# A change to a kernel

A Trainium2 kernel in Tile for eight cores. Each change is traced through the code before it is run; then its result is given, and at the end why.

## The inputs

From the reference program:

~~~python
D_MODEL = 2048
BATCH = 1
SEQ = 512
DEPTH = 1
D_MIX = D_MODEL
M_WIDTH = D_MIX // 2
M_HEADS = 4
M_HEAD_V = M_WIDTH // M_HEADS
M_HEAD_QK = M_HEAD_V // 2
M_CONV = 4
M_CHUNK = 64
S5_CH = D_MIX - M_WIDTH
S5_GROUP_CH = 16
S5_GROUPS = S5_CH // S5_GROUP_CH
S5_STATE = 64
D_FF = 5504
F_CONV = 3
EPS = 1e-6
C_XM = M_WIDTH
C_V = M_WIDTH
C_O = M_WIDTH
C_I = M_HEADS
C_F = M_HEADS
C_U = S5_CH
IN_COLS = C_XM + C_V + C_O + C_I + C_F + C_U
SPLITS = (C_XM, C_XM + C_V, C_XM + C_V + C_O, C_XM + C_V + C_O + C_I, C_XM + C_V + C_O + C_I + C_F)
kernel_name = "hybrid_mlstm_s5_convffn"
f32 = jnp.float32
_first_inputs = setup_float32
_narrow_inputs = setup_float32
~~~

The reference program's inputs, by name, type and shape, before any split over the cores:

~~~text
x: bfloat16 [1, 512, 2048]
norm_mix_g: bfloat16 [1, 2048]
w_in: bfloat16 [1, 2048, 4104]
m_conv_w: bfloat16 [1, 4, 1024]
m_conv_b: bfloat16 [1, 1024]
w_q: bfloat16 [1, 4, 256, 128]
w_k: bfloat16 [1, 4, 256, 128]
m_i_bias: bfloat16 [1, 4]
m_f_bias: bfloat16 [1, 4]
m_head_g: bfloat16 [1, 1024]
m_skip: bfloat16 [1, 1024]
s5_a_re: bfloat16 [1, 64, 64]
s5_a_im: bfloat16 [1, 64, 64]
s5_log_dt: bfloat16 [1, 64]
s5_b_re: bfloat16 [1, 64, 64, 16]
s5_b_im: bfloat16 [1, 64, 64, 16]
s5_c_re: bfloat16 [1, 64, 16, 64]
s5_c_im: bfloat16 [1, 64, 16, 64]
s5_d: bfloat16 [1, 1024]
s5_w_glu: bfloat16 [1, 1024, 1024]
s5_b_glu: bfloat16 [1, 1024]
w_out: bfloat16 [1, 2048, 2048]
norm_ffn_g: bfloat16 [1, 2048]
w_gate: bfloat16 [1, 2048, 5504]
w_val: bfloat16 [1, 2048, 5504]
f_conv_w: bfloat16 [1, 3, 5504]
f_conv_b: bfloat16 [1, 5504]
w_down: bfloat16 [1, 5504, 2048]
norm_final_g: bfloat16 [2048]
~~~

## The kernel

This version passes the check below. Parts that the changes do not touch are left out, as marked.

~~~python
import math
import concourse.bass as bass
from concourse import mybir
G8 = [list(range(8))]
AF = mybir.ActivationFunctionType
OP = mybir.AluOpType
BF = mybir.dt.bfloat16
F32 = mybir.dt.float32
I32 = mybir.dt.int32
EIGHT = ("core_a", "core_b", "hbm")
HEAD = ("core_a", "core_b")
NH = 2
TH = 256
KC = 8
NCH = TH // KC
FJ = 5
# ... lines 17 to 47 left out
def kernel(tc, ins, outs):
    nc = tc.nc
    out = outs[0]
    V, S, PL, PE, SY = nc.vector, nc.scalar, nc.gpsimd, nc.tensor, nc.sync
# ... lines 52 to 55 left out
    es = ExitStack()
    with es:
        cp = es.enter_context(tc.sbuf_pool(name="cp", bufs=1))
# ... lines 59 to 63 left out
        def T(shape, dt, name, tag=None):
            return cp.tile(shape, dt, name=name, tag=tag or name)
        def W(shape, dt, name, bufs=1):
            return wk.tile(shape, dt, name=name, bufs=bufs)
        def L(shape, dt, name, bufs=2):
            return late[0].tile(shape, dt, name=name, bufs=bufs)
        def accum(name="A"):
            return pA.tile([128, 512], F32, name="A")
        def mix(name="M"):
            return pM.tile([128, 512], F32, name="M")
# ... lines 74 to 77 left out
        def gather(dst, src, stream, pat="R p f -> S p R f"):
            with tc.collective(replica_groups=G8, shared_outs=[dst], sems=1, stream=stream) as cc:
                (r,) = cc.sems
                inc = cc.remote_dma_broadcast_einops(dst, src, remote_sem=r, repeat=pat)
                cc.wait_inc(r, inc, acquire=[dst])
        are = T([128, 4], BF, "are")
# ... lines 84 to 89 left out
        SY.dma_start(out=xt_tok[0], in_=xv[0])
        S.dma_start(out=are[:], in_=ins["s5_a_re"][0].rearrange("(q g) p -> (g p) q", g=2))
        SY.dma_start(out=xt_tok[1], in_=xv[1])
        S.dma_start(out=aim[:], in_=ins["s5_a_im"][0].rearrange("(q g) p -> (g p) q", g=2))
        for g in range(2):
            S.dma_start(out=ldt[g * 64:g * 64 + 64, :], in_=dview[g:g + 1, :].partition_broadcast(64))
        NR = 56
        NA = 16
        NB = 27
        prmb = T([NB - NA, 128], BF, "prmb")
        prmc = T([NR - NB, 128], BF, "prmc")
# ... lines 101 to 109 left out
        wux = T([128, 16, 384], BF, "wux")
        wu = wux[:].rearrange("p k f -> p (k f)")[:, 0:2048].rearrange("p (k f) -> p k f", k=16)
        wxm = wux[:].rearrange("p k f -> p (k f)")[:, 2048:6144].rearrange("p (k f) -> p k f", k=16)
        SY.dma_start(out=prma[0:16, :], in_=ins["norm_mix_g"][0].rearrange("(k p) -> k p", p=128))
        SY.dma_start(out=wu, in_=wiv[:, :, bass.ds(own * 128 + 3080, 128)])
        SY.dma_start(out=bre[:], in_=ins["s5_b_re"][0].rearrange("(q g) p c -> (g p) q c", g=2))
        SY.dma_start(out=bim[:], in_=ins["s5_b_im"][0].rearrange("(q g) p c -> (g p) q c", g=2))
        SY.dma_start(out=cre[:], in_=ins["s5_c_re"][0].rearrange("g c p -> (g c) p"))
        SY.dma_start(out=cim[:], in_=ins["s5_c_im"][0].rearrange("g c p -> (g c) p"))
        SY.dma_start(out=wxm, in_=wiv[:, :, bass.ds(hd2 * 256, 256)])
        wv = T([128, 16, 264], BF, "wv")
        SY.dma_start(out=wv[:, :, 0:256], in_=wiv[:, :, bass.ds(hd2 * 256 + 1024, 256)])
        SY.dma_start(out=wv[:, :, 256:264], in_=wiv[:, :, 3072:3080])
        ifb = T([128, 2], BF, "ifb")
        def late_params():
            def prm(r0, n, src, w=128):
                SY.dma_start(out=prmc[r0 - NB:r0 - NB + n, 0:w], in_=src)
            prm(27, 1, ins["m_head_g"][:, :])
            prm(28, 1, ins["m_skip"][:, :])
            prm(29, 1, ins["s5_b_glu"][:, :])
            prm(30, 2, ins["norm_ffn_g"][0].rearrange("(k p) -> k p", p=128))
            for t in range(3):
                prm(32 + t * 5, 5, ins["f_conv_w"][0, t, 0:640].rearrange("(j p) -> j p", p=128))
            prm(47, 3, ins["f_conv_w"][0][:, 640:688], FR)
            prm(50, 5, ins["f_conv_b"][0, 0:640].rearrange("(j p) -> j p", p=128))
            prm(55, 1, ins["f_conv_b"][:, 640:688], FR)
        SY.dma_start(out=xt_tok[2], in_=xv[2])
        SY.dma_start(out=xt_tok[3], in_=xv[3])
        wqk = T([128, 2, 2, 128], BF, "wqk")
        for i, nm in enumerate(("w_q", "w_k")):
            SY.dma_start(out=wqk[:, i], in_=ins[nm][0, 0].rearrange("(b p) f -> p b f", b=2))
        wo = T([128, 16, 128], BF, "wo")
        SY.dma_start(out=wo[:], in_=wiv[:, :, bass.ds(own * 128 + 2048, 128)])
        wglu = T([128, 8, 128], BF, "wglu")
        SY.dma_start(out=wglu[:], in_=ins["s5_w_glu"][0].rearrange("(k p) f -> p k f", p=128))
        xown = T([128, 4, 256], BF, "xown")
        SY.dma_start(out=xown[:], in_=ins["x"][0].rearrange("(t p) d -> p t d", p=128)[:, :, bass.ds(own * 256, 256)])
        wout = T([128, 16, 256], BF, "wout")
        SY.dma_start(out=wout[:], in_=ins["w_out"][0].rearrange("(k p) f -> p k f", p=128))
        gfr = T([128, 256], BF, "gfr")
        gv = ins["w_gate"][0].rearrange("(k p) f -> p k f", p=128)
        lv = ins["w_val"][0].rearrange("(k p) f -> p k f", p=128)
        dv = ins["w_down"][0].rearrange("(r x) f -> r x f", r=8)
        wg = [T([128, 16, 256], BF, "wga"), None]
        wl = [T([128, 16, 256], BF, "wla"), None]
# ... lines 155 to 157 left out
        def hold(dma, after):
            tc.add_manual_dep(
                dma.ins, after.ins.name,
                mybir.DependencyInfo(mybir.DependencyClass.Sync, mybir.DependencyReason.SCHED_ONLY),
                reason="let the exchange go first")
# ... lines 163 to 173 stand in the diff
            hold(SY.dma_start(out=wc[0][:, :, 0:176], in_=gv[:, :, 512:688]), after)
            hold(SY.dma_start(out=wc[0][:, :, 240:416], in_=lv[:, :, 512:688]), after)
            PL.tensor_copy(wc[0][:, :, 192:240], wc[0][:, :, 368:416])
        def load_down(r0, n, tag, after):
            w = T([128, n, FJ, 256], BF, f"wd{r0}", tag)
            for i in range(n):
                wd[r0 + i] = w[:, i]
                hold(SY.dma_start(out=w[:, i], in_=dv[r0 + i, 0:640].rearrange("(j p) f -> p j f", p=128)), after)
        def load_down_r(after):
            wdr[0] = T([FR, 8, 256], BF, "wdr", "wo")
            hold(SY.dma_start(out=wdr[0][:], in_=dv[:, 640:688].rearrange("r p f -> p r f")), after)
            hold(SY.dma_start(out=gfr[:], in_=ins["norm_final_g"].rearrange("(o f) -> o f", o=1).partition_broadcast(128)), after)
        idb = T([128, 128], BF, "idb")
        PL.memset(idb[:], 1.0)
        PL.affine_select(idb[:], idb[:], pattern=[[-1, 128]], compare_op=OP.is_equal, fill=0.0, base=0, channel_multiplier=1)
        idf = T([128, 128], F32, "idf")
        PL.memset(idf[:], 1.0)
        PL.affine_select(idf[:], idf[:], pattern=[[-1, 128]], compare_op=OP.is_equal, fill=0.0, base=0, channel_multiplier=1)
        triu = T([128, 128], F32, "triu")
        PL.memset(triu[:], 1.0)
        PL.affine_select(triu[:], triu[:], pattern=[[1, 128]], compare_op=OP.is_ge, fill=0.0, base=0, channel_multiplier=-1)
        onf = T([128, 128], F32, "onf")
        V.memset(onf[:], 1.0)
        onb = T([128, 128], BF, "onb")
        V.memset(onb[:], 1.0)
# ... lines 199 to 207 left out
        PL.iota(mi[:, 0:9], pattern=[[1, 9]], base=0, channel_multiplier=0)
        PL.iota(mi[:, 9:74], pattern=[[8, 65]], base=-8, channel_multiplier=0)
        PL.dma_start(out=prmb[0:8, :], in_=ins["m_conv_w"][:, :, :].flatten().rearrange("(r p) -> r p", p=128))
        PL.dma_start(out=prmb[8:10, :], in_=ins["m_conv_b"][0].rearrange("(i p) -> i p", i=2))
        PL.dma_start(out=prmb[10:11, :], in_=ins["s5_d"][:, :])
        for i, nm in enumerate(("m_i_bias", "m_f_bias")):
            PL.dma_start(out=ifb[:, i:i + 1], in_=ins[nm][:, :].partition_broadcast(128))
        PL.memset(prmc[:], 0.0)
        pca = T([128, NA], F32, "pca")
        pcb = T([128, NB - NA], F32, "pcb")
        pcc = T([128, NR - NB], F32, "pcc")
        def params(src, dst):
            n = src.shape[0]
            pp = tps()
            PE.transpose(pp[:, 0:n], src[:], idb[0:n, 0:n])
            V.tensor_copy(dst[:], pp[:, 0:n])
        def cols(i, n, P=128):
            t, o = (pca, 0) if i < NA else (pcb, NA) if i < NB else (pcc, NB)
            return t[0:P, i - o:i - o + n]
        def col(i, P=128):
            return cols(i, 1, P)
        stat = T([128, 4, 2], F32, "stat")
# ... lines 230 to 237 stand in the diff
                    for k in range(4):
                        PE.transpose(pv[:, k, t * 128:t * 128 + 128], xt_tok[2 * h + t][:, (kk * 4 + k) * 128:(kk * 4 + k + 1) * 128], idb[:])
                for k in range(4):
                    d = kk * 4 + k
                    if k % 2:
# ... lines 243 to 253 stand in the diff
                ms = W([128, 1], F32, "ms")
                V.tensor_tensor(ms[:], stat[:, t, 0:1], stat[:, t, 1:2], op=OP.add)
# ... lines 256 to 263 stand in the diff
        CA = T([128, KC, 2, 4, 32], BF, "CA")
        rho0 = T([128, 2, 4, NCH + 1], F32, "rho0")
        trig = T([128, 2, 4, NP], F32, "trig")
        sctx = ExitStack()
        st = sctx.enter_context(tc.sbuf_pool(name="st", bufs=1))
        Es = [st.tile([128, KC, 2, 4, 2, 16], BF, name="E")]
        V.memset(Es[0][:], 0.0)
        V.memset(Kt[:], 0.0)
        CT = st.tile([128, 2, 4, 2, 16], BF, name="CT")
        V.memset(CT[:], 0.0)
        V.memset(CA[:], 0.0)
        def X(shape, dt, name):
            return st.tile(shape, dt, name=name)
        def s5_a():
            dt_ = X([128, 4], F32, "dt_")
            S.activation(dt_[:], ldt[:], AF.Exp)
# ... lines 280 to 292 left out
            prod = T([128, 2, 4, NP], F32, "prod", "mG")
            V.tensor_tensor(prod[:, 1], bc(xt[:].unsqueeze(2), [128, 4, NP]), bc(mf[:].unsqueeze(1), [128, 4, NP]), op=OP.mult)
            V.tensor_scalar(prod[:, 0], prod[:, 1], 0.25, None, op0=OP.add)
            rnd = T([128, 2, 4, NP], F32, "rnd", "sG")
# ... lines 297 to 313 left out
            P = X([128, 2, 4, 9], F32, "P")
# ... lines 315 to 350 left out
        def s5_b(P, F):
            E = Es[0]
            def fj(r):
                return bc(F[:, r].rearrange("p q j -> p j q").unsqueeze(3), [128, KC, 4, 16])
            def bb(b):
                return bc(b[:].unsqueeze(1), [128, KC, 4, 16])
            for eng, ri, (b1, b2), op in ((V, 0, (bre, bim), OP.subtract), (PL, 1, (bim, bre), OP.add)):
                e1 = T([128, KC, 4, 16], F32, f"e1{ri}", f"hx{2 * ri}")
                e2 = T([128, KC, 4, 16], F32, f"e2{ri}", f"hx{2 * ri + 1}")
                eng.tensor_tensor(e1[:], fj(0), bb(b1), op=OP.mult)
                eng.tensor_tensor(e2[:], fj(1), bb(b2), op=OP.mult)
# ... lines 362 to 367 stand in the diff
                for j in range(4):
                    for ri in range(2):
                        PE.transpose(pv[:, j, ri, :], E[:, hh * 4 + j, ri].rearrange("p q g c -> p (q g c)"), idb[:])
                (V.tensor_copy if hh else S.copy)(ET[:, hh * 4:hh * 4 + 4], pv)
        def s5_c(P):
            E = Es[0]
            Cm = X([128, 2, 2, 64], BF, "Cm")
            for ri, c in enumerate((cre, cim)):
                S.copy(Cm[:, ri], bc(c[:].unsqueeze(1), [128, 2, 64]))
            p = tps()
            for ri in range(2):
                PE.transpose(p[:, ri * 128:ri * 128 + 128], Cm[:, ri].rearrange("p g s -> p (g s)"), idb[:])
            pcv = p[:, 0:256].rearrange("p (r q g c) -> p r q g c", r=2, q=4, g=2)
            CTc = X([128, 3, 4, 16], BF, "CTc")
            for g in range(2):
                sl = slice(64 * g, 64 * g + 64)
                V.tensor_copy(CTc[sl, 0:2], pcv[sl, :, :, g, :])
                S.copy(CT[sl, :, :, g, :], CTc[sl, 0:2])
            V.tensor_scalar(CTc[:, 2], CTc[:, 1], -1.0, None, op0=OP.mult)
            CTn = X([128, 4, 2, 16], BF, "CTn")
            S.mul(CTn[:], CT[:, 1], -1.0)
            def pw(r):
                return bc(P[:, r, :, 1:9].rearrange("p q t -> p t q").unsqueeze(3), [128, KC, 4, 16])
            def cc_(r):
                return bc(CTc[:, r].unsqueeze(1), [128, KC, 4, 16])
            CA5 = CA[:].rearrange("p t r q (g c) -> p t r q g c", g=2)
            for eng, ri, (x1, x2) in ((V, 0, (0, 1)), (PL, 1, (2, 0))):
                c1 = T([128, KC, 4, 16], F32, f"c1{ri}", f"hx{2 * ri}")
                c2 = T([128, KC, 4, 16], F32, f"c2{ri}", f"hx{2 * ri + 1}")
                eng.tensor_tensor(c1[:], pw(0), cc_(x1), op=OP.mult)
                eng.tensor_tensor(c2[:], pw(1), cc_(x2), op=OP.mult)
                for g in range(2):
                    sl = slice(64 * g, 64 * g + 64)
                    if ri == 0:
# ... lines 402 to 407 stand in the diff
                    for q in range(4):
                        PE.matmul(
                            pk[32 * q:32 * q + 32, j * 32:j * 32 + 32],
                            E[:, j, ri, q].rearrange("p g c -> p (g c)"),
                            CT[:, 0, q].rearrange("p g c -> p (g c)") if ri == 0 else CTn[:, q].rearrange("p g c -> p (g c)"),
                            start=(ri == 0), stop=(ri == 1), tile_position=(0, 32 * q),
# ... lines 414 to 431 stand in the diff
            for i in range(2):
# ... lines 433 to 440 stand in the diff
                r = rst[:, 2 * h + t:2 * h + t + 1]
                S.mul(gts[h][:, t].rearrange("p a b -> p (a b)"), p[:, 256:264], r)
                S.mul(vv[h][:, t].rearrange("p a b -> p (a b)"), p[:, 0:256], r)
        def proj_o(h):
            p = accum()
            for k in range(16):
                PE.matmul(p[:, 0:TH], wo[:, k, :], xT[h][:, k, :], start=(k == 0), stop=(k == 15))
            to = W([128, TH], F32, "to")
            V.tensor_tensor(to[:], p[:, 0:TH], rsr[h][:], op=OP.mult)
            S.activation(tho[h][:], to[:], AF.Tanh, scale=0.5)
        zin = T([128, 2, 4, NCH + 1], F32, "zin")
        zs = [T([128, 2, 4, NCH + 1], F32, f"zs{h}") for h in range(NH)]
        yg = [T([128, TH], BF, f"yg{h}") for h in range(NH)]
        yG, mG, sG = [None] * 2, [None] * 2, [None] * 2
        def s5(h):
            t1 = W([128, 2, 4, NCH], F32, "zt1")
            t2 = W([128, 2, 4, NCH], F32, "zt2")
            pvs = [mix() for q in range(4)]
            for ri in range(2):
                for s in range(KC):
                    for q in range(4):
                        sl = slice(32 * q, 32 * q + 32)
                        PE.matmul(pvs[q][:, ri * NCH:ri * NCH + NCH], ET[sl, KC - 1 - s, ri, :], uP[h][sl, s, :],
                                  start=(s == 0), stop=(s == KC - 1), tile_position=(32 * q, 0))
            k0 = 9 + NCH * h
            for q in range(4):
                pq = pvs[q][:, 0:2 * NCH].rearrange("p (r k) -> p r k", r=2)
                for tt, cs in ((t1, 0), (t2, 1)):
                    V.tensor_tensor(tt[:, :, q, :], pq, bc(trig[:, cs, q, k0 + 1:k0 + 1 + NCH].unsqueeze(1), [128, 2, NCH]), op=OP.mult)
            V.tensor_tensor(zin[:, 0, :, 1:], t1[:, 0], t2[:, 1], op=OP.add)
            V.tensor_tensor(zin[:, 1, :, 1:], t1[:, 1], t2[:, 0], op=OP.subtract)
            if h == 0:
                V.memset(zin[:, :, :, 0:1], 0.0)
            else:
                V.tensor_copy(zin[:, :, :, 0:1], zs[h - 1][:, :, :, NCH:NCH + 1])
            V.tensor_tensor_scan(
                zs[h][:].rearrange("p r q k -> p (r q k)"), rho0[:].rearrange("p r q k -> p (r q k)"),
                zin[:].rearrange("p r q k -> p (r q k)"), 0.0, op0=OP.mult, op1=OP.add)
            z = zs[h][:, :, :, 0:NCH]
            for tt, cs in ((t1, 0), (t2, 1)):
                V.tensor_tensor(tt[:], z, bc(trig[:, cs, :, k0:k0 + NCH].unsqueeze(1), [128, 2, 4, NCH]), op=OP.mult)
# ... lines 482 to 487 stand in the diff
                PE.matmul(py[:, j * NCH:TH], Kt[:, j, :], uf[:, 0:(KC - j) * NCH], start=(j == 0), stop=False, skip_group_check=True)
            for t in range(KC):
                for ri in range(2):
                    for q in range(4):
                        PE.matmul(py[32 * q:32 * q + 32, t * NCH:t * NCH + NCH], CA[:, t, ri, q, :], sb[:, ri, q, :],
# ... lines 493 to 501 stand in the diff
                V.tensor_scalar(hb[:], col(29), 0.5, None, op0=OP.mult)
            p = accum()
            for r in range(8):
                PE.matmul(p[:, 0:TH], wglu[:, r, :], yG[h][:, r, :], start=(r == 0), stop=(r == 7))
            tg = W([128, TH], F32, "tg")
            S.activation(tg[:], p[:, 0:TH], AF.Tanh, scale=0.5, bias=hb[:])
# ... lines 508 to 524 stand in the diff
        lf = [T([128, 2], F32, f"lf{h}") for h in range(NH)]
        av = [T([128, 2], F32, f"av{h}") for h in range(NH)]
        ab = [T([128, 2], F32, f"ab{h}") for h in range(NH)]
        Am = [T([128, TH], F32, f"Am{h}") for h in range(NH)]
        LS = math.log(128.0 ** -0.5)
        def mlstm_conv(h):
            p = mix()
            for i in range(2):
                for t in range(4):
                    PE.matmul(p[:, i * TH:i * TH + TH], dgw[:, i, t, :], xms[:, i, h * TH + t:h * TH + t + TH], start=(t == 0), stop=(t == 3))
            th = W([128, 2, TH], F32, "cth")
            sx = W([128, 2, TH], F32, "csx")
            for i in range(2):
# ... lines 538 to 543 stand in the diff
                    PE.matmul(p[:, i * TH:i * TH + TH], wqk[:, i, b, :], cc2[h][:, b, :], start=(b == 0), stop=(b == 1))
            S.copy(qk[h][:].rearrange("p a b -> p (a b)"), p[:])
        def mlstm_gates(h):
            gi = W([128, 2, 2], F32, "gi")
            V.tensor_tensor(gi[:], gts[h][:, :, :, bass.ds(head, 1)].squeeze(3), bc(ifb[:].unsqueeze(1), [128, 2, 2]), op=OP.add)
            ii, ff = gi[:, :, 0], gi[:, :, 1]
            af = W([128, 2], F32, "af")
            V.scalar_tensor_tensor(af[:], ff, -1.0, ff, op0=OP.mult, op1=OP.max)
            tf = W([128, 2], F32, "tf")
            S.activation(tf[:], af[:], AF.Tanh, scale=0.5)
            S.activation(tf[:], tf[:], AF.Ln, scale=0.5, bias=half[:])
            V.scalar_tensor_tensor(lf[h][:], ff, 0.0, tf[:], op0=OP.min, op1=OP.add)
            p = mix()
            prev = [lf[g][:, t:t + 1] for g in range(h + 1) for t in range(2)]
            for t in range(2):
                n = 2 * h + t
                PE.matmul(p[:, t:t + 1], triu[:], lf[h][:, t:t + 1], start=True, stop=(n == 0))
                for m in range(n):
                    PE.matmul(p[:, t:t + 1], onf[:], prev[m], start=False, stop=(m == n - 1))
            bs = W([128, 2], F32, "bs")
# ... lines 564 to 574 stand in the diff
            Em = W([128, TH], F32, "Em")
            V.tensor_tensor(Em[:], p[:, TH:2 * TH], Am[h][:], op=OP.add)
# ... lines 577 to 589 stand in the diff
                ps = mix()
                PE.matmul(ps[:, i0:TH], qk[g][:, 1, t * 128:t * 128 + 128], qk[h][:, 0, i0:TH], start=True, stop=True)
# ... lines 592 to 608 stand in the diff
                    PE.matmul(pq[:, t:t + 1], sq[:, i, t * 128:t * 128 + 128], c256[:], start=(i == 0), stop=(i == 2))
# ... lines 610 to 620 stand in the diff
            V.tensor_scalar(skc[:], cc2[h][:].rearrange("p a b -> p (a b)")[:, bass.ds(par * TH, TH)], gsc[:, 1:2], None, op0=OP.mult)
            t1 = W([128, TH], F32, "mt1")
            V.tensor_tensor(t1[:], pn[:, bass.ds(par * TH, TH)], rr[:], op=OP.mult)
            V.scalar_tensor_tensor(t1[:], t1[:], gsc[:, 0:1], skc[:], op0=OP.mult, op1=OP.add)
            mm = T([128, TH], BF, f"mm{h}")
# ... lines 626 to 631 stand in the diff
        x1k = [None] * 4
        xG = [None] * 2
        stG = [T([128, 8, 2], F32, f"stG{h}") for h in range(NH)]
        rsF = [T([128, TH], BF, f"rsF{h}") for h in range(NH)]
        def resid_setup():
            p = tps()
            pv = p.rearrange("p (c t) -> p c t", c=2)
            for t in range(4):
                for c in range(2):
                    PE.transpose(pv[:, c, t * 128:t * 128 + 128], xown[:, t, c * 128:c * 128 + 128], idb[:])
# ... lines 642 to 653 stand in the diff
            xG[h] = T([128, 8, 2, TH], BF, f"xG{h}", f"xT{h}")
            gather(xG[h][:].rearrange("p r c t -> p r (c t)"), xm_[:].rearrange("p c t -> p (c t)"), "x")
            x1[h] = L([128, 2, TH], F32, "x1", 1)
# ... lines 657 to 662 stand in the diff
                    PE.matmul(ps[:, t:t + 1], sq[:, c, t * 128:t * 128 + 128], onb[:, 0:1], start=(c == 0), stop=(c == 1))
# ... lines 664 to 670 stand in the diff
            V.tensor_scalar(sm[:], sm[:], 1.0 / 2048, 1e-6, op0=OP.mult, op1=OP.add)
            PL.tensor_tensor(sm[:], sm[:], mhalf[:, 0:2], op=OP.pow)
            pr = mix()
            for t in range(2):
                dg = W([128, 128], F32, f"dr{t}")
                V.tensor_scalar(dg[:], idf[:], sm[:, t:t + 1], None, op0=OP.mult)
                PE.matmul(pr[:, t * 128:t * 128 + 128], onf[:], dg[:], start=True, stop=True)
            S.copy(rsF[h][:], pr[:, 0:TH])
        def resid_back(h):
            for t in range(2):
                p = mix()
                for c in range(2):
                    PE.transpose(p[:, c * 128:c * 128 + 128], x1[h][:, c, t * 128:t * 128 + 128], idf[:])
                x1k[2 * h + t] = T([128, 256], F32, f"x1k{2 * h + t}", ("cc0", "cc1", "qk0", "qk1")[2 * h + t])
                S.copy(x1k[2 * h + t][:], p[:, 0:256])
        glb = [None] * (FJ + 1)
        hG = [[None] * (FJ + 1) for h in range(NH)]
        HTAG = (("hx0", "hx1", "hx2", "hx3", "ET", "yG"), ("mG", "hx0", "hx1", "hx2", "hx3", "ET"))
        GTAG = ("zs0", "zs1", "zin", "rho0", "Am0", "Am1")
        def ffn(h, j):
            p = accum()
            P = 128 if j < FJ else FR
            if h == 0:
                glb[j] = T([128, 2 + 512], BF, f"glb{j}", GTAG[j])
                PL.memset(glb[j][:, 0:2], 0.0)
            if j < FJ:
                for n in range(2):
                    for k in range(16):
                        w = (wg, wl)[n][j // 2][:, k, (j % 2) * 128:(j % 2) * 128 + 128] if j < 4 else wc[0][:, k, n * 240:n * 240 + 128]
                        last_mm[0] = PE.matmul(p[:, n * TH:n * TH + TH], w, xG[h][:, k // 2, k % 2, :], start=(k == 0), stop=(k == 15))
                pg, pl = p[:, 0:TH], p[:, TH:2 * TH]
                wi = [col(32 + t * 5 + j) for t in range(3)]
                bi = col(50 + j)
            else:
                for k in range(16):
                    last_mm[0] = PE.matmul(p[0:112, 0:TH], wc[0][:, k, 128:240], xG[h][:, k // 2, k % 2, :], start=(k == 0), stop=(k == 15))
                vs = L([FR, TH], F32, "vs")
                S.copy(vs[:], p[64:112, 0:TH])
                pg, pl = p[0:FR, 0:TH], vs[:]
                wi = [col(47 + t, FR) for t in range(3)]
                bi = col(55, FR)
            return p, pg, pl, wi, bi, P
        def ffn_e(h, j, st):
            p, pg, pl, wi, bi, P = st
            g = glb[j]
            o = h * TH
            V.tensor_tensor(g[0:P, 2 + o:2 + o + TH], pg, rsF[h][0:P, :], op=OP.mult)
            a = L([128, TH], F32, "fa")
            S.activation(a[0:P], g[0:P, 2 + o:2 + o + TH], AF.Identity, scale=wi[2], bias=bi)
            V.scalar_tensor_tensor(a[0:P], g[0:P, 1 + o:1 + o + TH], wi[1], a[0:P], op0=OP.mult, op1=OP.add)
            V.scalar_tensor_tensor(a[0:P], g[0:P, o:o + TH], wi[0], a[0:P], op0=OP.mult, op1=OP.add)
            ge = L([128, TH], BF, "ge")
            S.activation(ge[0:P], a[0:P], AF.Gelu_apprx_tanh)
            V.tensor_tensor(ge[0:P], ge[0:P], rsF[h][0:P, :], op=OP.mult)
            hd = L([128, TH], BF, "hid", 3)
            V.tensor_tensor(hd[0:P], ge[0:P], pl, op=OP.mult)
            hG[h][j] = T([128 if j < FJ else FR, 8, TH], BF, f"hG{h}_{j}", HTAG[h][j])
            gather(hG[h][j][:], hd[0:P], "h")
        def down(t):
            h, tl = t // 2, t % 2
            p = accum()
            n = 0
            for j in range(FJ + 1):
                for r in range(8):
                    rhs = wd[r][:, j, :] if j < FJ else wdr[0][:, r, :]
                    PE.matmul(p[:, 0:256], hG[h][j][:, r, tl * 128:tl * 128 + 128], rhs, start=(n == 0), stop=(n == 8 * FJ + 7))
# ... lines 737 to 741 left out
            S.activation(jk[:], x2[:], AF.Square, accum_out=msg[:, 128:129])
# ... lines 743 to 745 left out
            sm = L([128, 1], F32, "osum")
            V.tensor_reduce(sm[:], oG[:, :, 128:129].rearrange("p r o -> p o r"), axis=mybir.AxisListType.X, op=OP.add)
            V.tensor_scalar(sm[:], sm[:], 1.0 / 2048, 1e-6, op0=OP.mult, op1=OP.add)
            PL.tensor_tensor(sm[:], sm[:], mhalf[:, 0:1], op=OP.pow)
# ... lines 750 to 812 stand in the diff
            ffn_e(1, j, ffn(1, j))
        for t in range(2, 4):
            down(t)
~~~

## The check

Each version is built for the chip and then run in the instruction-level simulator with its race detector on. The run must end, and the outputs must be finite and agree with the reference within bounds. A version can fail by a data race, a semaphore race, a deadlock, NaN or inf, wrong values, a read of memory that it has not written, or a refusal by the build. The simulator fills memory that was never written with NaN and refuses most reads of bytes that still belong to an earlier tile. Tile gives a tile its slot at its first write; tiles of one tag take their slots in the order in which the code first writes them, while other ready work may be reordered; a deadlock over slots is found when the kernel is built. The race detector takes semaphore waits and drains, with what follows from them, as order. Queue order serves between TensorE's matmuls and transposes, except in the row-tile case below; on another engine it does not order a compute instruction's write after an earlier compute instruction's read, whatever the distance. It also counts as data races, when nothing orders them, two engines on one PSUM bank and 32-partition quadrant, reads included; two matmuls from different row tiles of one tiling mode into one bank and quadrant; and two Pool instructions in which different Q7 cores both read or both write the same 16 partitions, the cores being counted from each operand's start partition. A wait on an engine's compute instruction covers its earlier compute instructions. Most reads of SBUF or PSUM bytes last written under another tensor's name are refused, padding included.

## Change 1, to the kernel above

~~~diff
--- before.py
+++ after.py
@@ -163,11 +163,11 @@
         def load_ffn_a():
             SY.dma_start(out=wg[0][:], in_=gv[:, :, 0:256])
             SY.dma_start(out=wl[0][:], in_=lv[:, :, 0:256])
-        def load_ffn_b():
+        def load_ffn_b(a0, a1):
             wg[1] = T([128, 16, 256], BF, "wgb", "xtok0")
             wl[1] = T([128, 16, 256], BF, "wlb", "xtok1")
-            SY.dma_start(out=wg[1][:], in_=gv[:, :, 256:512])
-            SY.dma_start(out=wl[1][:], in_=lv[:, :, 256:512])
+            hold(SY.dma_start(out=wg[1][:], in_=gv[:, :, 256:512]), a0)
+            hold(SY.dma_start(out=wl[1][:], in_=lv[:, :, 256:512]), a1)
         def load_ffn_c(after):
             wc[0] = T([128, 16, 416], BF, "wgc", "wux")
             PL.memset(wc[0][:, :, 176:192], 0.0)
@@ -230,8 +230,8 @@
         rst = T([128, 4], F32, "rst")
         xT = [T([128, 16, TH], BF, f"xT{h}") for h in range(NH)]
         rsr = [T([128, TH], F32, f"rsr{h}") for h in range(NH)]
-        def norm_x(h):
-            for kk in range(4):
+        def norm_x(h, kks=range(4)):
+            for kk in kks:
                 p = pM.tile([128, 1024], BF, name="M")
                 pv = p.rearrange("p (k t) -> p k t", k=4)
                 for t in range(2):
@@ -243,11 +243,11 @@
                         S.activation(xT[h][:, d, :], pv[:, k, :], AF.Identity, scale=col(d))
                     else:
                         V.tensor_scalar(xT[h][:, d, :], pv[:, k, :], col(d), None, op0=OP.mult)
-        def stat_x(h):
-            pr = mix()
+        def stat_v(h):
+            dgs = []
             for t in (2 * h, 2 * h + 1):
                 xx = xt_tok[t]
-                jj = T([128, 2, 1024], BF, f"junk{t}", "yG")
+                jj = T([128, 2, 1024], BF, f"junk{t}", "junk")
                 j1, j2 = jj[:, 0], jj[:, 1]
                 S.activation(j1, xx[:, 0:1024], AF.Square, accum_out=stat[:, t, 0:1])
                 V.scalar_tensor_tensor(j2, xx[:, 1024:2048], 1.0, xx[:, 1024:2048], op0=OP.mult, op1=OP.mult, accum_out=stat[:, t, 1:2])
@@ -256,8 +256,13 @@
                 V.tensor_scalar(ms[:], ms[:], 1.0 / 2048, 1e-6, op0=OP.mult, op1=OP.add)
                 PL.tensor_tensor(rst[:, t:t + 1], ms[:], mhalf[:, 0:1], op=OP.pow)
                 dg = W([128, 128], F32, f"dx{t % 2}")
-                V.tensor_scalar(dg[:], idf[:], rst[:, t:t + 1], None, op0=OP.mult)
-                PE.matmul(pr[:, (t % 2) * 128:(t % 2) * 128 + 128], onf[:], dg[:], start=True, stop=True)
+                PL.tensor_scalar(dg[:], idf[:], rst[:, t:t + 1], None, op0=OP.mult)
+                dgs.append(dg)
+            return dgs
+        def stat_p(h, dgs):
+            pr = mix()
+            for t in range(2):
+                PE.matmul(pr[:, t * 128:t * 128 + 128], onf[:], dgs[t][:], start=True, stop=True)
             S.copy(rsr[h][:], pr[:, 0:TH])
         Kt = T([128, KC, 128], BF, "Kt")
         ET = T([128, KC, 2, 128], BF, "ET")
@@ -362,6 +367,8 @@
                 for g in range(2):
                     sl = slice(64 * g, 64 * g + 64)
                     (V if g else eng).tensor_tensor(E[sl, :, ri, :, g, :], e1[sl], e2[sl], op=op)
+        def s5_bt():
+            E = Es[0]
             for hh in range(2):
                 p = tps()
                 pv = p.rearrange("p (j r s) -> p j r s", j=4, r=2)
@@ -402,6 +409,9 @@
                         V.tensor_tensor(CA5[sl, :, 0, :, g, :], c1[sl], c2[sl], op=OP.subtract)
                     else:
                         (V if g else PL).tensor_tensor(CA5[sl, :, 1, :, g, :], c1[sl], c2[sl], op=OP.subtract)
+            return CTn
+        def s5_k(CTn):
+            E = Es[0]
             pk = mix()
             for j in range(KC):
                 for ri in range(2):
@@ -414,18 +424,23 @@
                         )
             for q in range(4):
                 sl = slice(32 * q, 32 * q + 32)
-                V.tensor_copy(Kt[sl, :, sl], pk[sl, 0:256].rearrange("p (j c) -> p j c", j=KC))
+                (V.tensor_copy if q % 2 else S.copy)(Kt[sl, :, sl], pk[sl, 0:256].rearrange("p (j c) -> p j c", j=KC))
         uP = [T([128, KC, NCH], BF, f"uP{h}") for h in range(NH)]
+        def params_late():
+            params(prmc, pcc)
+            V.tensor_scalar(gsc[:], cols(27, 2), 0.5, None, op0=OP.mult)
         xms = T([128, 2, 3 + 512], BF, "xms")
         V.memset(xms[:, :, 0:3], 0.0)
         vv = [T([128, 2, 2, 128], BF, f"vv{h}") for h in range(NH)]
         gts = [T([128, 2, 2, 4], F32, f"gts{h}") for h in range(NH)]
         tho = [T([128, TH], BF, f"tho{h}") for h in range(NH)]
         last_mm = [None]
-        def proj_u(h):
+        def proj_u(h, mid=None):
             p = accum()
             for k in range(16):
                 last_mm[0] = PE.matmul(p[:, 0:TH], wu[:, k, :], xT[h][:, k, :], start=(k == 0), stop=(k == 15))
+            if mid:
+                mid()
             V.tensor_tensor(uP[h][:], p[:, 0:TH].rearrange("p (k s) -> p s k", s=KC), rsr[h][:].rearrange("p (k s) -> p s k", s=KC), op=OP.mult)
         def proj_xm(h):
             p = accum()
@@ -433,8 +448,8 @@
                 for k in range(16):
                     PE.matmul(p[:, i * TH:i * TH + TH], wxm[:, k, i * 128:i * 128 + 128], xT[h][:, k, :], start=(k == 0), stop=(k == 15))
             V.tensor_tensor(xms[:, :, 3 + TH * h:3 + TH * h + TH], p[:].rearrange("p (i t) -> p i t", i=2), bc(rsr[h][:].unsqueeze(1), [128, 2, TH]), op=OP.mult)
-        def proj_v(h):
-            for t in range(2):
+        def proj_v(h, ts=range(2)):
+            for t in ts:
                 p = accum()
                 for k in range(16):
                     last_mm[0] = PE.matmul(p[:, 0:264], xT[h][:, k, t * 128:t * 128 + 128], wv[:, k, :], start=(k == 0), stop=(k == 15))
@@ -482,6 +497,8 @@
             sb = W([128, 2, 4, NCH], BF, "sb")
             V.tensor_tensor(sb[:, 0], t1[:, 0], t2[:, 1], op=OP.subtract)
             V.tensor_tensor(sb[:, 1], t1[:, 1], t2[:, 0], op=OP.add)
+            return sb
+        def s5_y(h, sb):
             py = accum()
             uf = uP[h][:].rearrange("p s k -> p (s k)")
             for j in range(KC):
@@ -493,9 +510,10 @@
                                   start=False, stop=(t == KC - 1 and ri == 1), tile_position=(0, 32 * q), skip_group_check=True)
             y2 = W([128, TH], F32, "y2")
             V.scalar_tensor_tensor(y2[:], uf, col(26), py[:, 0:TH], op0=OP.mult, op1=OP.add)
-            S.activation(yg[h][:], y2[:], AF.Gelu_apprx_tanh)
+            yi = S.activation(yg[h][:], y2[:], AF.Gelu_apprx_tanh)
             yG[h] = T([128, 8, TH], BF, f"yG{h}", "yG")
             gather(yG[h][:], yg[h][:], "y")
+            return yi
         hb = T([128, 1], F32, "hb")
         def glu(h):
             if h == 0:
@@ -508,17 +526,18 @@
             yh = W([128, TH], F32, "yh")
             V.tensor_scalar(yh[:], yg[h][:], 0.5, None, op0=OP.mult)
             sm = T([128, TH], BF, f"sm{h}")
-            V.scalar_tensor_tensor(sm[:].rearrange("p (k s) -> p s k", s=KC), tg[:].rearrange("p (s k) -> p s k", s=KC), 1.0,
+            si = V.scalar_tensor_tensor(sm[:].rearrange("p (k s) -> p s k", s=KC), tg[:].rearrange("p (s k) -> p s k", s=KC), 1.0,
                                    yh[:].rearrange("p (s k) -> p s k", s=KC), op0=OP.add, op1=OP.mult)
             sG[h] = T([128, 8, TH], BF, f"sG{h}", "sG")
             gather(sG[h][:], sm[:], "s")
+            return si
         dgw = T([128, 2, 4, 128], BF, "dgw")
         hcb = T([128, 2], F32, "hcb")
         gsc = T([128, 2], F32, "gsc")
         def mlstm_setup():
             for i in range(2):
                 for t in range(4):
-                    V.tensor_scalar(dgw[:, i, t, :], idb[:], col(16 + 2 * t + i), None, op0=OP.mult)
+                    PL.tensor_scalar(dgw[:, i, t, :], idb[:], col(16 + 2 * t + i), None, op0=OP.mult)
             V.tensor_scalar(hcb[:], cols(24, 2), 0.5, None, op0=OP.mult)
         cc2 = [T([128, 2, TH], BF, f"cc{h}") for h in range(NH)]
         qk = [T([128, 2, TH], BF, f"qk{h}") for h in range(NH)]
@@ -538,6 +557,7 @@
                 S.activation(th[:, i], p[:, i * TH:i * TH + TH], AF.Tanh, scale=0.5, bias=hcb[:, i:i + 1])
                 S.activation(sx[:, i], p[:, i * TH:i * TH + TH], AF.Identity, scale=0.5, bias=hcb[:, i:i + 1])
             V.scalar_tensor_tensor(cc2[h][:], th[:], 1.0, sx[:], op0=OP.add, op1=OP.mult)
+        def mlstm_qk(h):
             p = mix()
             for i in range(2):
                 for b in range(2):
@@ -564,11 +584,17 @@
             V.tensor_copy(bs[:], p[:, 0:2])
             V.tensor_tensor(av[h][:], ii, bs[:], op=OP.subtract)
             V.tensor_scalar(ab[h][:], av[h][:], LS, None, op0=OP.add)
-            p = mix()
+            dgs = {}
             for n, src in enumerate((av[h], bs)):
                 for t in range(2):
-                    dg = W([128, 128], F32, f"dg{n}{t}")
-                    V.tensor_scalar(dg[:], idf[:], src[:, t:t + 1], None, op0=OP.mult)
+                    dgs[n, t] = W([128, 128], F32, f"dg{n}{t}")
+                    (V if n else PL).tensor_scalar(dgs[n, t][:], idf[:], src[:, t:t + 1], None, op0=OP.mult)
+            return dgs
+        def mlstm_gates2(h, dgs):
+            p = mix()
+            for n in range(2):
+                for t in range(2):
+                    dg = dgs[n, t]
                     PE.matmul(p[:, n * TH + t * 128:n * TH + t * 128 + 128], onf[:], dg[:], start=True, stop=True)
             init = 0.0 if h == 0 else Am[h - 1][:, TH - 1:TH]
             V.tensor_tensor_scan(Am[h][:], zer[:], p[:, 0:TH], init, op0=OP.max, op1=OP.max)
@@ -577,13 +603,12 @@
             S.activation(Em[:], Em[:], AF.Exp, scale=-1.0)
             return Em
         def mlstm_attn(h, Em):
-            pn, pd = mix(), mix()
             njt = 2 * h + 2
             prs = []
             for jt in range(njt):
                 g, t = jt // 2, jt % 2
                 i0 = max(0, jt * 128 - h * TH)
-                w = W([128, TH], BF, "wexp")
+                w = W([128, TH], BF, "wexp", 2)
                 S.activation(w[:, i0:TH], Am[h][:, i0:TH], AF.Exp, scale=-1.0, bias=ab[g][:, t:t + 1])
                 if g == h:
                     PL.affine_select(w[:, i0:i0 + 128], w[:, i0:i0 + 128], pattern=[[1, 128]], compare_op=OP.is_ge, fill=0.0, base=0, channel_multiplier=-1)
@@ -592,17 +617,21 @@
                 st_ = wk.tile([128, TH], BF, name="sT", bufs=4)
                 V.tensor_tensor(st_[:, i0:TH], ps[:, i0:TH], w[:, i0:TH], op=OP.mult)
                 prs.append((st_, g, t, i0))
+                if jt % 2:
+                    yield
+            pd, pn = mix(), mix()
+            for n, (st_, g, t, i0) in enumerate(prs):
+                PE.matmul(pd[:, i0:TH], onb[:], st_[:, i0:TH], start=(n == 0), stop=(n == njt - 1), skip_group_check=True)
             for vt in range(2):
                 for n, (st_, g, t, i0) in enumerate(prs):
                     PE.matmul(pn[:, vt * TH + i0:vt * TH + TH], vv[g][:, t, vt, :], st_[:, i0:TH], start=(n == 0), stop=(n == njt - 1), skip_group_check=True)
-            for n, (st_, g, t, i0) in enumerate(prs):
-                PE.matmul(pd[:, i0:TH], onb[:], st_[:, i0:TH], start=(n == 0), stop=(n == njt - 1), skip_group_check=True)
             D = W([128, TH], F32, "D")
             S.activation(D[:], pd[:, 0:TH], AF.Abs)
             V.tensor_tensor(D[:], D[:], Em[:], op=OP.max)
             sq = W([128, 3, TH], BF, "sq")
             S.activation(sq[:, 0:2].rearrange("p a b -> p (a b)"), pn[:], AF.Square)
             S.activation(sq[:, 2], D[:], AF.Square, scale=math.sqrt(2e-6))
+            yield
             pq = mix()
             for t in range(2):
                 for i in range(3):
@@ -610,11 +639,15 @@
             rs = W([128, 2], F32, "rs")
             V.tensor_scalar(rs[:], pq[:, 0:2], 1e-37, None, op0=OP.max)
             PL.tensor_tensor(rs[:], rs[:], mhalf[:, 0:2], op=OP.pow)
-            pr = mix()
+            dgs = []
             for t in range(2):
                 dg = W([128, 128], F32, f"dr{t}")
                 V.tensor_scalar(dg[:], idf[:], rs[:, t:t + 1], None, op0=OP.mult)
-                PE.matmul(pr[:, t * 128:t * 128 + 128], onf[:], dg[:], start=True, stop=True)
+                dgs.append(dg)
+            yield
+            pr = mix()
+            for t in range(2):
+                PE.matmul(pr[:, t * 128:t * 128 + 128], onf[:], dgs[t][:], start=True, stop=True)
             rr = W([128, TH], F32, "rrep")
             S.copy(rr[:], pr[:, 0:TH])
             skc = W([128, TH], F32, "skc")
@@ -626,6 +659,7 @@
             V.scalar_tensor_tensor(mm[:], tho[h][:], 1.0, t1[:], op0=OP.add, op1=OP.mult)
             mG[h] = T([128, 8, TH], BF, f"mG{h}", "mG")
             gather(mG[h][:], mm[:], "m")
+            yield
         xres = T([128, 2, 512], BF, "xres")
         xrg = T([128, 2, 512], BF, "xrg")
         x1 = [None] * 2
@@ -642,12 +676,17 @@
             S.copy(xres[:], pv)
             for c in range(2):
                 V.tensor_scalar(xrg[:, c, :], xres[:, c, :], col(30 + c), None, op0=OP.mult)
+        pouts = [None] * 2
+        def outp_m(h):
+            p = pouts[h] = accum()
+            for c in range(2):
+                for k in range(8):
+                    PE.matmul(p[:, c * TH:c * TH + TH], wout[:, k, c * 128:c * 128 + 128], mG[h][:, k, :], start=(k == 0 and c == 0), stop=False, skip_group_check=True)
         def outp(h):
-            p = accum()
+            p = pouts[h]
             for c in range(2):
-                for k in range(16):
-                    src = mG[h] if k < 8 else sG[h]
-                    PE.matmul(p[:, c * TH:c * TH + TH], wout[:, k, c * 128:c * 128 + 128], src[:, k % 8, :], start=(k == 0), stop=(k == 15))
+                for k in range(8, 16):
+                    PE.matmul(p[:, c * TH:c * TH + TH], wout[:, k, c * 128:c * 128 + 128], sG[h][:, k % 8, :], start=False, stop=(k == 15), skip_group_check=True)
             xm_ = T([128, 2, TH], BF, f"xmsg{h}")
             for c in range(2):
                 V.scalar_tensor_tensor(xm_[:, c], p[:, c * TH:c * TH + TH], col(30 + c), xrg[:, c, h * TH:h * TH + TH], op0=OP.mult, op1=OP.add)
@@ -657,6 +696,8 @@
             V.tensor_tensor(x1[h][:], p[:].rearrange("p (c t) -> p c t", c=2), xres[:, :, h * TH:h * TH + TH], op=OP.add)
             sq = W([128, 2, TH], BF, "xsq")
             sqi = S.activation(sq[:], x1[h][:], AF.Square)
+            return sqi, sq
+        def outp_t(h, sq):
             ps = mix()
             for t in range(2):
                 for c in range(2):
@@ -664,7 +705,6 @@
             ss = T([128, 2], F32, f"ss{h}")
             V.tensor_copy(ss[:], ps[:, 0:2])
             gather(stG[h][:], ss[:], "t")
-            return sqi
         def outp_b(h):
             sm = W([128, 2], F32, "ssum")
             V.tensor_reduce(sm[:], stG[h][:].rearrange("p r t -> p t r"), axis=mybir.AxisListType.X, op=OP.add)
@@ -750,63 +790,89 @@
             ot = T([128, 8, 256], BF, f"ot{t}", "sG")
             V.tensor_scalar(ot[:], oG[:, :, 0:128].bitcast(BF), sm[:], None, op0=OP.mult)
             SY.dma_start(out=out[0, t * 128:t * 128 + 128, :], in_=ot[:].rearrange("p r f -> p (r f)"))
+        es.enter_context(tc.manual_schedule(engines={mybir.EngineType.PE}))
         P_, F_ = s5_a()
         params(prma, pca)
         norm_x(0)
-        stat_x(0)
+        dx0 = stat_v(0)
         s5_b(P_, F_)
-        proj_u(0)
-        with tc.issue_after(last_mm[0].ins):
-            params(prmb, pcb)
+        proj_u(0, lambda: stat_p(0, dx0))
+        params(prmb, pcb)
         mlstm_setup()
         proj_xm(0)
         late_params()
-        s5_c(P_)
+        s5_bt()
+        proj_v(0, [0])
+        sb0 = s5(0)
+        mlstm_conv(0)
+        CTn = s5_c(P_)
+        proj_v(0, [1])
+        g0 = mlstm_gates(0)
+        mlstm_qk(0)
+        s5_k(CTn)
+        proj_o(0)
+        load_ffn_a()
+        E0 = mlstm_gates2(0, g0)
+        yi0 = s5_y(0, sb0)
+        dx1 = stat_v(1)
+        norm_x(1, [0, 1])
+        at0 = mlstm_attn(0, E0)
+        next(at0)
+        norm_x(1, [2, 3])
+        next(at0)
         sctx.close()
         late[0] = es.enter_context(tc.sbuf_pool(name="lt", bufs=1, reuse_waits="tile"))
-        mlstm_conv(0)
-        proj_v(0)
-        E0 = mlstm_gates(0)
-        norm_x(1)
-        stat_x(1)
-        with tc.issue_after(last_mm[0].ins):
-            params(prmc, pcc)
-        V.tensor_scalar(gsc[:], cols(27, 2), 0.5, None, op0=OP.mult)
-        s5(0)
-        load_ffn_a()
-        load_ffn_b()
-        proj_o(0)
-        mlstm_attn(0, E0)
+        stat_p(1, dx1)
         proj_u(1)
-        s5(1)
+        next(at0)
+        params_late()
         proj_xm(1)
-        glu(0)
+        next(at0)
+        si0 = glu(0)
+        load_ffn_b(yi0, si0)
+        resid_setup()
+        proj_v(1, [0])
+        outp_m(0)
+        proj_v(1, [1])
+        go0, sq0 = outp(0)
+        sb1 = s5(1)
+        proj_o(1)
+        outp_t(0, sq0)
         mlstm_conv(1)
-        resid_setup()
-        proj_v(1)
-        E1 = mlstm_gates(1)
-        go0 = outp(0)
-        proj_o(1)
+        g1 = mlstm_gates(1)
+        yi1 = s5_y(1, sb1)
+        mlstm_qk(1)
         load_ffn_c(go0)
         load_down(6, 2, "CA", go0)
         load_down(0, 3, "wv", go0)
         load_down_r(go0)
-        mlstm_attn(1, E1)
+        E1 = mlstm_gates2(1, g1)
+        at1 = mlstm_attn(1, E1)
+        next(at1)
+        st = ffn(0, 0)
+        outp_b(0)
+        next(at1)
         glu(1)
-        st = ffn(0, 0)
-        with tc.issue_after(last_mm[0].ins):
-            outp_b(0)
+        next(at1)
         ffn_e(0, 0, st)
+        st = ffn(0, 1)
+        next(at1)
+        ffn_e(0, 1, st)
+        next(at1)
         resid_back(0)
-        go1 = outp(1)
+        ffn_e(0, 2, ffn(0, 2))
+        outp_m(1)
+        go1, sq1 = outp(1)
+        st = ffn(0, 3)
+        outp_t(1, sq1)
+        ffn_e(0, 3, st)
         load_down(3, 3, "wout", go1)
         resid_back(1)
-        for j in range(1, FJ + 1):
-            ffn_e(0, j, ffn(0, j))
-        st = ffn(1, 0)
-        with tc.issue_after(last_mm[0].ins):
-            outp_b(1)
-        ffn_e(1, 0, st)
+        st = ffn(0, 4)
+        outp_b(1)
+        ffn_e(0, 4, st)
+        ffn_e(0, 5, ffn(0, 5))
+        ffn_e(1, 0, ffn(1, 0))
         for t in range(2):
             down(t)
         for j in range(1, FJ + 1):
~~~

### Trace

1. The diff in order.
- `load_ffn_b(a0, a1)`: the loads into tags `xtok0`/`xtok1` gain `hold` edges.
- `norm_x(h, kks)`: subset of the four passes.
- `stat_x` splits into `stat_v` (junk moves to its own tag `junk`, `dg` made on Pool) and `stat_p` (one M bank).
- `s5_b` splits off `s5_bt`; `s5_c` splits off `s5_k`; the `Kt` copies alternate ScalarE and VectorE.
- `params_late`, `proj_u(mid)` and `proj_v(ts)` are added.
- `s5` splits off `s5_y`; `glu` returns `si`; `dgw` moves to Pool.
- `mlstm_conv`, `mlstm_gates` and `mlstm_attn` are cut (the last is a generator; `wexp` gets two slots).
- `outp` splits into `outp_m`, `outp`, `outp_t`.
- The driver is reordered under `manual_schedule` for PE.

2. Generator counts. For `at0`, `njt = 2`: yields come after jt=1, after `sq`, after `dgs`, and after the gather, which is four. The driver has four `next(at0)`, and `outp_m(0)`, which reads `mG[0]`, follows the fourth. For `at1`, `njt = 4`: yields at jt=1 and jt=3, then three more, which is five. Five `next(at1)` precede `outp_m(1)`. No body is left unfinished and none raises StopIteration.

3. Does any read come before its writer in the new order? `ET` is written in `s5_bt` before `s5(0)`. `Kt` and `CA` come before `s5_y(0)`. `rsr[0]` is written by the `mid` call inside `proj_u(0)`, ahead of the VectorE multiply. `tho[0]` comes before the fourth `next(at0)`. `gsc` is written in `params_late`, between the third and fourth `next(at0)`, where `gsc[:, 1:2]` is first read. `hb` reads `col(29)` in `glu(0)`, and `col(30)` is read in `resid_setup`, both after `pcc` exists. `xms` columns 256 to 514 for `mlstm_conv(1)` follow `proj_xm(1)`, with columns 256..258 from half 0. `stG[0]` is gathered in `outp_t(0)`, before `outp_b(0)`. Each has its writer earlier, under the same name.

4. M slots with PE held to code order. `s5` opens four M tiles together, so the passing kernel likely has at least four slots. `pd` and `pn` open at the second `next(at0)`; `pn` lives to the fourth. Between them come `stat_p` (one), `pq` (one) and `pr` (one). `pd` ends at `D`, so at most three are needed at once. In `at1`, `outp_b(0)` comes before `pd` and `pn` open, and `pq`, `pr` follow one at a time. Neither `s5(1)` nor a `norm_x` pass falls inside a life of `pn`. Four slots suffice.

5. Accumulator slots. `outp_m(0)` holds one while `proj_v(1, [1])` uses another. `ffn(0,0)` holds one through `glu(1)`. `outp_m(1)` is finished by `outp(1)` before `ffn(0,3)`. At most two are live. The depth of `pA` is in an omitted line. In the old order an accumulator was never held across another one, so depth two rests on an unseen line.

6. Written bits in `outp_m`. The c=0, k=0 matmul starts and clears the bits of the whole bank over four quadrants. For c=0, k=1..7 add to columns 0..255. For c=1, k=0 has `start=False`, and columns 256..511 have clear bits, so it overwrites; the PSUM rule in the Trainium skill is that a matmul without the first flag overwrites where the bit is clear. Then k=8..15 add in both halves, `sG` indexed 0..7. The tile keeps its bank, and PE work between goes to other banks. In the attention, the second `start` on `pn` (vt=1) clears bits only after vt=0 is complete. Sums are right.

7. Is `pk` read by two engines at once? `S.copy` takes q=0 and 2, VectorE q=1 and 3; the slices are partitions 32q..32q+31, one quadrant each. The PSUM page of the Trainium skill counts collisions by bank and quadrant, so these four copies never share one. The writes to `Kt` are disjoint blocks, after the memset by tracked dependence.

8. Pool operands. `PL.tensor_scalar` on `dgw`, `dx` and `dg0t` reads `idb` or `idf` and a `[128,1]` column of `pcb`, `rst` or `av`: all SBUF, all starting at partition 0 with 128 partitions. Each Q7 core keeps its own 16 partitions, and no PSUM operand appears.

9. Single-slot work tiles across the cuts. `dr0`/`dr1` are made at the third `next(at0)` and read at the fourth, with `params_late` and `proj_xm(1)` between. In `at1` they are made at the fourth; `outp_b(0)` has used them already and `outp_b(1)` comes later. `sb`, `dg`, `dx`, `xsq` and `Em` each have no second allocation inside a life. `sT` has four slots for four tiles in `at1`. `x1` has one slot; `resid_back(0)` reads `x1[0]` before `outp(1)` writes `x1[1]`. No slot cycle.

10. Shared tags. `yG1` in `s5_y(1)` follows `glu(0)`. `sG1` follows `outp(0)`. `mG1` follows `outp_m(0)`. `xG1` over `xT1` follows `proj_o(1)`. `CA` is reloaded after `s5_y(1)`, `wv` after `proj_v(1)`, `wout` after `outp(1)`. `x1k0` and `x1k1` over `cc0` and `cc1` come after the last `next(at1)` read `cc2[1]`. `glb4` over `Am0` comes after `gates2(1)`. `hG0_5` over `yG` follows `glu(1)`. The order holds for each.

11. Could the `hold` edges close a cycle? `yi0` and `si0` come earlier in code than the loads. `wgb` is read first in `ffn(0,2)`, long after `glu(0)`. Every dependence points backwards in code order, so in-order PE can always advance.

12. Pool lifetime. `sctx.close()` moves past `s5_k`, the last reader of `E`, `CT` and `CTn`; the first `L` tile is `x1` in `outp(0)`, later. `st = ffn(...)` rebinds the name used by `X`, but the last `X` call is in `s5_c`.

13. Space. `junk` adds 2·1024·2 = 4096 bytes and `wexp` 512. Tiles in omitted lines prevent a total; the visible ones are large, so a refusal for space stays a residual risk.

14. Weighing. No printed line gives a fault. The riskiest new access is the split accumulation across `outp_m` and `outp`, closed by `start=(k == 0 and c == 0)` with one bank held in `pouts[h]`. Remaining doubt is SBUF space and the depth of `pA`. The forecast is that it passes.

Verdict before the run: it passes the check (chance of passing: 79 in 100).

### Result

The version passed the check.

## Why change 1 passed

A near version deadlocked:

~~~text
concourse.bass_interp.DeadlockException: Deadlock detected!
Tile wgc_1447 (needed by I-1448, InstMemset from kernel.py::173) is waiting for a slot of tag 'wux' of pool 'cp' (bufs=1); all of that tag's slots are held by wux_131.
Tile glb3_1787 (needed by I-1788, InstMemset from kernel.py::733) is waiting for a slot of tag 'rho0' of pool 'cp' (bufs=1); all of that tag's slots are held by rho0_201.
Tile junk2_881 (needed by I-882, InstActivation from kernel.py::252) is waiting for a slot of tag 'yG' of pool 'cp' (bufs=1); all of that tag's slots are held by yG0_875.
[cut]
~~~

From that version to this one:

~~~diff
--- before.py
+++ after.py
@@ -248,5 +248,5 @@
             for t in (2 * h, 2 * h + 1):
                 xx = xt_tok[t]
-                jj = T([128, 2, 1024], BF, f"junk{t}", "yG")
+                jj = T([128, 2, 1024], BF, f"junk{t}", "junk")
                 j1, j2 = jj[:, 0], jj[:, 1]
                 S.activation(j1, xx[:, 0:1024], AF.Square, accum_out=stat[:, t, 0:1])
@@ -436,8 +436,10 @@
         tho = [T([128, TH], BF, f"tho{h}") for h in range(NH)]
         last_mm = [None]
-        def proj_u(h):
+        def proj_u(h, mid=None):
             p = accum()
             for k in range(16):
                 last_mm[0] = PE.matmul(p[:, 0:TH], wu[:, k, :], xT[h][:, k, :], start=(k == 0), stop=(k == 15))
+            if mid:
+                mid()
             V.tensor_tensor(uP[h][:], p[:, 0:TH].rearrange("p (k s) -> p s k", s=KC), rsr[h][:].rearrange("p (k s) -> p s k", s=KC), op=OP.mult)
         def proj_xm(h):
@@ -795,6 +797,5 @@
         dx0 = stat_v(0)
         s5_b(P_, F_)
-        proj_u(0)
-        stat_p(0, dx0)
+        proj_u(0, lambda: stat_p(0, dx0))
         params(prmb, pcb)
         mlstm_setup()
~~~

The fragile place is where `stat_v(1)` was moved: it now runs after `s5_y(0)`, which gathers `yG0` into tag `yG`. Under `manual_schedule` for PE, `stat_p(1, dx1)` precedes `glu(0)`, whose matmuls are the last readers of `yG0`.

In the near version `junk2` also had tag `yG`. The chain was:
- `stat_p(1)` needs `dgs`, then `rst`, then `stat`, written by the activation whose scratch output is `junk2`.
- `junk2` needs the slot of `yG0`.
- That slot frees only after the matmuls of `glu(0)`, which PE may not issue before `stat_p(1)`.

The message states the middle link: `junk2_881` waits for tag `yG`, held by `yG0_875`. The PE link follows from the driver's order. The waits on `wux` and `rho0` are likely consequences, since `proj_xm(1)` and `s5(1)` sit behind the blocked PE stream.

`f"junk{t}", "junk"` removes the link: the holder of that slot is `junk1`, finished long before. The other two hunks mend something the message does not name: in the near version `proj_u(0)` multiplied by `rsr[0]` before `stat_p(0)` had written it. That is likely not this deadlock, since the printed lines of the message name waits for slots and none for `rsr[0]`.

The old kernel shared `yG` safely because `stat_x(1)` came before `s5(0)`, so all four junk tiles preceded `yG0`, and PE order was not fixed. The rule, that a slot is taken at first write in code order and that the build finds deadlocks over slots, comes from the stated check and the message.

On a chip. No chip run of this version is shown, and a pass in the simulator leaves that open.

The trace in hindsight. The forecast was right. Step 11 comes nearest to the deciding fact with "Every dependence points backwards in code order", but it does not test the waits for slots. Step 1 notes that junk gets its own tag, and step 10 checks `yG1` against `glu(0)`; neither asks what `junk2` on `yG` would have done to `stat_p(1)` ahead of `glu(0)`. The pass settles the doubts of steps 5 and 13, the depth of `pA` and the SBUF space, both resting on left-out lines. Step 4's count of at least four M slots holds for this version: with PE order fixed, `s5` writes all four tiles of `pvs` before any is finished, and the build passed.

To carry over. When PE order is fixed and work is moved, check for each shared tag with one slot (`bufs=1`) that the earlier tile's last PE reader does not stand behind a PE instruction that needs the later tile of that tag.
